# A change to a kernel

A Trainium2 kernel in Tile for eight cores. Each change is traced through the code before it is run; then its result is given, and at the end why.

## The inputs

From the reference program:

~~~python
D_MODEL = 1024
BATCH = 1
SEQ = 2048
DEPTH = 1
MIX_WIDTH = D_MODEL
CONV_WIDTH = MIX_WIDTH // 2
SGU_WIDTH = MIX_WIDTH - CONV_WIDTH
HEAD_DIM = 64
CONV_HEADS = CONV_WIDTH // HEAD_DIM
SGU_HEADS = SGU_WIDTH // HEAD_DIM
CONV_K = 3
CHUNK = 128
IN_COLS = 3 * CONV_WIDTH + 2 * SGU_WIDTH
D_FF = ((8 * D_MODEL // 3 + 255) // 256) * 256
N_MOD = 6
EPS = 1e-6
kernel_name = "hybrid_shortconv_chunked_sgu_adaln"
_first_inputs = setup_float32
_narrow_inputs = setup_float32
_drawn_inputs = setup_float32
def setup_float32(seed: int = 0) -> dict:
    key = jax.random.key(0)
    ks = jax.random.split(key, 20)
    f32 = jnp.float32
    nrm = lambda k, shape, scale: jax.random.normal(k, shape, f32) * scale
    gain = lambda k, shape: 1.0 + 0.02 * jax.random.normal(k, shape, f32)
    return {
        "x": nrm(ks[0], (BATCH, SEQ, D_MODEL), 1.0),
        "c": nrm(ks[1], (BATCH, D_MODEL), 1.0),
        "w_mod": nrm(ks[2], (DEPTH, D_MODEL, N_MOD * D_MODEL), D_MODEL ** -0.5),
        "b_mod": nrm(ks[3], (DEPTH, N_MOD * D_MODEL), 0.01),
        "norm_mix": gain(ks[4], (DEPTH, D_MODEL)),
        "w_in": nrm(ks[5], (DEPTH, D_MODEL, IN_COLS), D_MODEL ** -0.5),
        "conv_w": nrm(ks[6], (DEPTH, CONV_K, CONV_WIDTH), CONV_K ** -0.5),
        "v_norm": gain(ks[7], (DEPTH, SGU_WIDTH)),
        "w_s": nrm(ks[8], (DEPTH, SGU_HEADS, CHUNK, CHUNK), CHUNK ** -0.5),
        "b_s": gain(ks[9], (DEPTH, SGU_HEADS, CHUNK)),
        "out_norm_a": gain(ks[10], (DEPTH, CONV_WIDTH)),
        "out_norm_b": gain(ks[11], (DEPTH, SGU_WIDTH)),
        "w_out": nrm(ks[12], (DEPTH, MIX_WIDTH, D_MODEL), MIX_WIDTH ** -0.5),
        "norm_ffn": gain(ks[13], (DEPTH, D_MODEL)),
        "w_up": nrm(ks[14], (DEPTH, D_MODEL, 2 * D_FF), D_MODEL ** -0.5),
        "w_down": nrm(ks[15], (DEPTH, D_FF, D_MODEL), D_FF ** -0.5),
        "norm_final": gain(ks[16], (D_MODEL,)),
    }
def setup_float32(seed=0):
    import zlib
    import numpy as np
    out = dict(_first_inputs(seed))
    spreads = {}
    factors = {'b_mod': 3.433,
     'norm_mix': 3.884,
     'v_norm': 8.0,
     'b_s': 8.0,
     'out_norm_a': 7.032,
     'out_norm_b': 7.067,
     'norm_ffn': 4.388,
     'norm_final': 2.906}
    for name, (base, spread) in spreads.items():
        noise = np.random.default_rng([zlib.crc32(name.encode()), seed]).standard_normal(out[name].shape)
        drawn = base * np.exp(spread * noise) if base else spread * noise
        out[name] = __import__('jax').numpy.asarray(drawn.astype(out[name].dtype))
    for name, factor in factors.items():
        out[name] = (out[name] * factor).astype(out[name].dtype)
    return out
def setup_float32(seed=0):
    out = dict(_narrow_inputs(seed))
    wider = {'v_norm': 6.12, 'b_s': 4.27, 'out_norm_a': 3.33, 'out_norm_b': 3.36, 'norm_final': 3.24}
    for name, times in wider.items():
        mean = out[name].mean()
        out[name] = (mean + times * (out[name] - mean)).astype(out[name].dtype)
    return out
def setup_float32(seed=0):
    import zlib
    import numpy as np
    out = dict(_drawn_inputs(seed))
    spreads = {}
    factors = {}
    for name, (base, spread) in spreads.items():
        noise = np.random.default_rng([zlib.crc32(name.encode()), seed]).standard_normal(out[name].shape)
        drawn = base * np.exp(spread * noise) if base else spread * noise
        out[name] = __import__('jax').numpy.asarray(drawn.astype(out[name].dtype))
    for name, factor in factors.items():
        out[name] = (out[name] * factor).astype(out[name].dtype)
    return out
def setup_inputs():
    return {k: jnp.asarray(v).astype(jnp.bfloat16) for k, v in setup_float32(0).items()}
~~~

## The kernel

This version passes the check below.

~~~python
from contextlib import ExitStack
import numpy as np
import concourse.bass as bass
from concourse import mybir
from concourse.libnrt import PhysicalAddress
from concourse.replica_groups import get_dma_mask_from_physical, logical_to_physical_core_id
F32 = mybir.dt.float32
BF = mybir.dt.bfloat16
ALU = mybir.AluOpType
AF = mybir.ActivationFunctionType
ET = mybir.EngineType
D = 1024
R = 256
FF = 2816
NF = FF // 128
EPS = 1e-6
def input_shard_spec():
    eight = ("core_a", "core_b", "hbm")
    return {"c": (None, eight), "w_mod": (None, eight, None)}
def kernel(tc, ins, outs):
    with tc.manual_schedule(), ExitStack() as es:
        body(tc, ins, outs, es)
def body(tc, ins, outs, es):
    nc = tc.nc
    x = ins["x"][0]
    w_in, w_out = ins["w_in"][0], ins["w_out"][0]
    w_up, w_down = ins["w_up"][0], ins["w_down"][0]
    w_mod, b_mod = ins["w_mod"][0], ins["b_mod"][0]
    out = outs[0][0]
    V, S, G, T, SP = nc.vector, nc.scalar, nc.gpsimd, nc.tensor, nc.sync
    cnp = np.zeros((128, 256), np.float32)
    cnp[:, :128] = (np.arange(128)[:, None] % 64 == np.arange(128)[None, :] % 64)
    cnp[:, 128:] = (np.arange(128)[:, None] % 32 == np.arange(128)[None, :] % 32)
    cst_d = nc.inline_tensor(cnp, name="cst_tab")
    msk_d = nc.inline_tensor(
        (np.arange(8)[:, None] > 0).astype(np.float32) * np.ones((8, 128), np.float32), name="msk_tab"
    )
    gf_d = nc.dram_tensor("gf_row", [D], BF)
    cp = es.enter_context(tc.tile_pool(name="cst", bufs=1))
    wp = es.enter_context(tc.tile_pool(name="w", bufs=11))
    tp = es.enter_context(tc.tile_pool(name="tmp", bufs=3))
    pp = es.enter_context(tc.psum_pool(name="ps", bufs=6))
    ps2 = es.enter_context(tc.psum_pool(name="ps2", bufs=2))
    early = tc.tile_pool(name="early", bufs=1)
    ep = early.__enter__()
    def ps_tile(shape, dt, name):
        return pp.tile(shape, dt, tag="acc", name=name)
    def ps_small(shape, dt, name):
        return ps2.tile(shape, dt, tag="small", name=name)
    def after(later, earlier, why):
        tc.add_manual_dep(
            later.ins,
            earlier.ins.name,
            mybir.DependencyInfo(mybir.DependencyClass.Sync, mybir.DependencyReason.DATA),
            reason=why,
        )
    grp = [list(range(8))]
    ev1 = cp.tile([32, 512], BF, name="ev1")
    cc1 = ExitStack()
    cc = cc1.enter_context(tc.collective(replica_groups=grp, shared_outs=[ev1[:]], sems=1))
    cT = cp.tile([128, 1], BF, name="cT")
    SP.dma_start(cT[:], ins["c"][0].rearrange("(k p) -> p k", p=128), allow_slow_non_contiguous=True)
    wm1 = ep.tile([128, 2048], BF, name="wm1")
    SP.dma_start(wm1[:], w_mod[:, 0:2048])
    pid = SP.partition_id()
    row0 = pid * R
    xr = [ep.tile([128, D], BF, name=f"xr{b}") for b in range(2)]
    for b in range(2):
        SP.dma_start(xr[b][:], x[bass.ds(row0 + b * 128, 128), :])
    ident_b = cp.tile([128, 128], BF, name="identb")
    G.memset(ident_b[:], 0.0)
    G.affine_select(
        ident_b[:], ident_b[:], pattern=[[-1, 128]], compare_op=ALU.not_equal, fill=1.0, base=0, channel_multiplier=1
    )
    id32 = cp.tile([32, 8, 4], F32, name="id32")
    G.memset(id32[:], 0.0)
    G.affine_select(
        id32[:], id32[:], pattern=[[-4, 8], [-1, 4]], compare_op=ALU.not_equal, fill=1.0, base=0, channel_multiplier=1
    )
    warm = ep.tile([128, 512], BF, name="warm")
    V.memset(warm[:], 1.0)
    def pe_warm(n, name):
        wps = ps_small([128, 512], F32, name)
        for _ in range(n):
            T.matmul(wps[:], warm[:, 0:128], warm[:], start=True, stop=True)
    halff = cp.tile([128, 2], F32, name="halff")
    V.memset(halff[:], -0.5)
    onesc = cp.tile([128, 1], BF, name="onesc")
    V.memset(onesc[:], 1.0)
    def powm(dst, src):
        G.tensor_tensor(dst, src, halff[: dst.shape[0], : dst.shape[1]], ALU.pow)
    w_loads = []
    def throttled(ins_):
        if len(w_loads) >= 2:
            after(ins_, w_loads[-2], "keep the DMA queues short")
        w_loads.append(ins_)
    def wload(view, kk, name, split=1):
        t = wp.tile([128, 4096], BF, tag="w8", name=name)
        n = view.shape[1] * view.shape[2]
        tv = t[:, :n].rearrange("p (k c) -> p k c", k=kk)
        if split == 1:
            throttled(SP.dma_start(tv, view))
        return tv
    wiv = w_in.rearrange("(k p) c -> p k c", p=128)
    wov = w_out.rearrange("(k p) c -> p k c", p=128)
    wuv = w_up.rearrange("(k p) c -> p k c", p=128)
    wdv = w_down.rearrange("(k p) c -> p k c", p=128)
    wi_v = wload(wiv[:, :, 2048:2560], 8, "wi_v", split=2)
    vrA = ep.tile([56, 128], BF, name="vrA")
    SP.dma_start(vrA[0:48, :], b_mod.rearrange("(k p) -> k p", p=128))
    SP.dma_start(vrA[48:56, :], ins["norm_mix"].rearrange("o (k p) -> (o k) p", p=128))
    SP.dma_start(wi_v[:, 0:2, :], wiv[:, 0:2, 2048:2560])
    dmy = tp.tile([1, 2], F32, tag="dmy", name="dmy")
    S.activation(dmy[:], halff[0:1, :], AF.Gelu_apprx_tanh)
    cth = ep.tile([128, 1], F32, name="cth")
    S.activation(cth[:], cT[:], AF.Tanh, scale=0.5)
    chx = cp.tile([128, 1], F32, name="chx")
    V.tensor_scalar(chx[:], cT[:], 0.5, None, ALU.mult)
    cact = cp.tile([128, 1], BF, name="cact")
    V.scalar_tensor_tensor(cact[:], cth[:], 1.0, chx[:], ALU.add, ALU.mult)
    def matvec(dst, wm, base):
        for g in range(4):
            T.matmul(
                dst[32 * g : 32 * g + 32, :],
                cact[:, 0:1].to_broadcast([128, 32]),
                wm[:, base[g] : base[g] + 512],
                start=True,
                stop=True,
                tile_position=(0, 32 * g),
                skip_group_check=True,
            )
    sel4 = cp.tile([32, 4], BF, name="sel4")
    selr = cp.tile([32, 4], F32, name="selr")
    V.tensor_reduce(selr[:], id32[:].rearrange("p r g -> p g r"), mybir.AxisListType.X, ALU.add)
    V.tensor_copy(sel4[:], selr[:])
    def ev_gather(dst, ev, ntile, start):
        for q in range(ntile):
            T.matmul(
                dst[:, q, :], ev[:, q * 128 : (q + 1) * 128], sel4[:],
                start=start and q == 0, stop=True, skip_group_check=True,
            )
    ssx = cp.tile([128, 2, 2], F32, name="ssx")
    mpx = cp.tile([128, 2], F32, name="mpx")
    mex = cp.tile([128, 2], F32, name="mex")
    rx = cp.tile([128, 2], F32, name="rx")
    xn = [ep.tile([128, D], BF, name=f"xn{b}") for b in range(2)]
    xrp = [ps_tile([128, 8, 128], BF, f"xrp{b}") for b in range(2)]
    xnp = [[ps_tile([128, 4, 128], BF, f"xnp{b}{e}") for e in range(2)] for b in range(2)]
    xT = ep.tile([128, 8, R], BF, name="xT")
    def tr_xr(b):
        for k in range(8):
            T.transpose(xrp[b][:, k, :], xr[b][:, k * 128 : (k + 1) * 128], ident_b[:])
    def tr_xn(b):
        for k in range(8):
            T.transpose(xnp[b][k % 2][:, k // 2, :], xn[b][:, k * 128 : (k + 1) * 128], ident_b[:])
    def x_sq(b):
        XS = 384 if b == 0 else 640
        scr = tp.tile([128, D], BF, tag="scr", name=f"scr{b}")
        S.activation(scr[:, 0:XS], xr[b][:, 0:XS], AF.Square, accum_out=ssx[:, b, 0:1])
        V.scalar_tensor_tensor(
            scr[:, XS:D], xr[b][:, XS:D], 1.0, xr[b][:, XS:D], ALU.mult, ALU.mult, accum_out=ssx[:, b, 1:2]
        )
    def x_mean_pow(b):
        V.tensor_scalar(mpx[:, b : b + 1], ssx[:, b, 1:2], 1.0 / D, EPS, ALU.mult, ALU.add)
        V.scalar_tensor_tensor(
            mex[:, b : b + 1], ssx[:, b, 0:1], 1.0 / D, mpx[:, b : b + 1], ALU.mult, ALU.add
        )
        powm(rx[:, b : b + 1], mex[:, b : b + 1])
    def x_norm(b):
        V.tensor_scalar(xn[b][:], xr[b][:], rx[:, b : b + 1], None, ALU.mult)
    pe_warm(7, "warm0")
    m1p = ps_small([128, 512], F32, "m1p")
    matvec(m1p, wm1, [0, 512, 1024, 1536])
    m1 = cp.tile([128, 512], BF, name="m1")
    m1c = S.activation(m1[:], m1p[:], AF.Copy)
    inc = cc.remote_dma_broadcast_einops(ev1[:], m1[0:128:32, :], remote_sem=cc.sems[0], repeat="R p f -> S (R p) f")
    cc.wait_inc(cc.sems[0], inc, acquire=[ev1[:]])
    x_sq(0)
    x_mean_pow(0)
    for k0, k1 in ((2, 4), (4, 8)):
        l1 = SP.dma_start(wi_v[:, k0:k1, :], wiv[:, k0:k1, 2048:2560])
        after(l1, m1c, "the broadcast goes first")
    w_loads.append(l1)
    wi_u = wload(wiv[:, :, 1536:2048], 8, "wi_u")
    x_sq(1)
    tr_xr(0)
    pe_warm(3, "warm1")
    vtA = cp.tile([128, 56], F32, name="vtA")
    vpA = ps_small([128, 56], BF, "vpA")
    msp = ps_small([128, 4, 4], F32, "msp")
    T.transpose(vpA[:], vrA[:], ident_b[0:56, 0:56])
    for q in range(4):
        T.matmul(
            msp[:, q, :], vrA[0:16, :], ident_b[0:16, q:16:4], start=q == 0, stop=False, skip_group_check=True
        )
    tr_xr(1)
    x_norm(0)
    x_mean_pow(1)
    V.tensor_copy(vtA[:], vpA[:])
    nmT = vtA[:, 48:56]
    ev_gather(msp, ev1, 4, False)
    tr_xn(0)
    S.activation(xT[:, :, 0:128], xrp[0][:], AF.Copy)
    tri = cp.tile([128, 128], BF, name="tri")
    G.memset(tri[:], 1.0)
    G.affine_select(tri[:], tri[:], pattern=[[1, 128]], compare_op=ALU.is_ge, fill=0.0, base=0, channel_multiplier=-1)
    xh = ep.tile([2, D], BF, name="xh")
    prev = SP.snap((pid + 7) % 8)
    SP.dma_start(xh[:], x.rearrange("(r s) d -> r s d", s=R)[bass.ds(prev, 1), R - 2 : R, :].squeeze(0))
    mskt = cp.tile([128, 1], F32, name="mskt")
    SP.dma_start(mskt[:], msk_d[bass.ds(pid, 1), :].rearrange("a p -> p a"))
    wsr = ep.tile([128, 8, 128], BF, name="wsr")
    throttled(SP.dma_start(wsr[:], ins["w_s"][0].rearrange("h i j -> i h j")))
    vrB = ep.tile([32, 128], BF, name="vrB")
    SP.dma_start(vrB[0:8, :], ins["norm_ffn"].rearrange("o (k p) -> (o k) p", p=128))
    SP.dma_start(vrB[8:12, :], ins["out_norm_a"].rearrange("o (k p) -> (o k) p", p=128))
    SP.dma_start(vrB[12:16, :], ins["out_norm_b"].rearrange("o (k p) -> (o k) p", p=128))
    SP.dma_start(vrB[16:20, :], ins["v_norm"].rearrange("o (k p) -> (o k) p", p=128))
    SP.dma_start(vrB[20:32, :], ins["conv_w"][0].rearrange("j (k p) -> (j k) p", p=128))
    wi_c = wload(wiv[:, :, 512:1024], 8, "wi_c")
    bsb = cp.tile([128, 4, 128], BF, name="bsb")
    bsv = ins["b_s"][0].rearrange("(t two) i -> two t i", two=2)
    for two in range(2):
        SP.dma_start(bsb[64 * two : 64 * two + 64, :, :], bsv[two : two + 1].broadcast_to([64, 4, 128]))
    cst = cp.tile([128, 256], F32, name="cstt")
    SP.dma_start(cst[:], cst_d[:, :])
    ssel = {64: cst[:, 0:128], 32: cst[:, 128:256]}
    wi_h = wload(wiv[:, :, 1024:1536], 8, "wi_h")
    wm2 = ep.tile([128, 4096], BF, name="wm2")
    throttled(SP.dma_start(wm2[:], w_mod[:, 2048:6144]))
    wi_b = wload(wiv[:, :, 0:512], 8, "wi_b")
    wo_t = [None, None]
    for half in (1, 0):
        wo_t[half] = wload(wov[:, 4 * half : 4 * half + 4, :], 4, f"wo{half}")
    wu_t = []
    for g0 in range(0, 12, 4):
        wu_t.append(
            (
                wload(wuv[:, :, g0 * 128 : (g0 + 4) * 128], 8, f"wg{g0}"),
                wload(wuv[:, :, FF + g0 * 128 : FF + (g0 + 4) * 128], 8, f"wu{g0}"),
            )
        )
    nfb2 = cp.tile([128, 512], BF, name="nfb2")
    nfb4 = cp.tile([128, 256], BF, name="nfb4")
    s_m = cp.tile([128, 8], F32, name="s_m")
    V.scalar_tensor_tensor(
        s_m[:].rearrange("p (g q) -> p g q", g=2), msp[:, :, 2:4].rearrange("p q g -> p g q"), 1.0,
        nmT.rearrange("p (g q) -> p g q", g=2), ALU.add, ALU.mult,
    )
    sh_t = cp.tile([128, 8], F32, name="sh_m")
    V.tensor_copy(sh_t[:].rearrange("p (g q) -> p g q", g=2), msp[:, :, 0:2].rearrange("p q g -> p g q"))
    sh_m = sh_t[:, 0:8]
    hT = ep.tile([128, 8, R + 2], BF, name="hT")
    vn = ep.tile([128, 2, 512], BF, name="vn")
    ssv = cp.tile([128, 2], F32, name="ssv")
    pv = [ps_tile([128, 512], F32, f"pv{b}") for b in range(2)]
    def h_col(b, k):
        cb = slice(2 + b * 128, 130 + b * 128)
        src = xnp[b][k % 2][:, k // 2, :]
        if k % 2 == 1:
            S.activation(hT[:, k, cb], src, AF.Identity, scale=s_m[:, k : k + 1], bias=sh_m[:, k : k + 1])
        else:
            V.tensor_scalar(hT[:, k, cb], src, s_m[:, k : k + 1], sh_m[:, k : k + 1], ALU.mult, ALU.add)
    def v_mm(b, k):
        T.matmul(
            pv[b][:], hT[:, k, 2 + b * 128 : 130 + b * 128], wi_v[:, k, :], start=k == 0, stop=k == 7
        )
    for k in range(8):
        h_col(0, k)
        if k == 2:
            x_norm(1)
        v_mm(0, k)
        if k == 3:
            tr_xn(1)
    S.activation(xT[:, :, 128:256], xrp[1][:], AF.Copy)
    for k in range(8):
        h_col(1, k)
    scrh = tp.tile([128, D], BF, tag="scr", name="scrh")
    ssh = cp.tile([2, 1], F32, name="ssh")
    V.scalar_tensor_tensor(scrh[0:2, :], xh[:], 1.0, xh[:], ALU.mult, ALU.mult, accum_out=ssh[:])
    meh = cp.tile([2, 1], F32, name="meh")
    V.tensor_scalar(meh[:], ssh[:], 1.0 / D, EPS, ALU.mult, ALU.add)
    rh = cp.tile([2, 1], F32, name="rh")
    powm(rh[:], meh[:])
    xhn = ep.tile([2, D], BF, name="xhn")
    V.tensor_scalar(xhn[:], xh[:], rh[:, 0:1], None, ALU.mult)
    for k in range(8):
        v_mm(1, k)
    cc1.close()
    ev2 = ep.tile([32, 1024], BF, name="ev2")
    cc2 = ExitStack()
    cc = cc2.enter_context(tc.collective(replica_groups=grp, shared_outs=[ev2[:]], sems=1))
    vg = []
    for b in range(2):
        vgt = tp.tile([128, 512], BF, tag="vg", name=f"vg{b}")
        S.activation(vgt[:], pv[b][:], AF.Gelu_apprx_tanh)
        vg.append(vgt)
        sq = tp.tile([128, 512], BF, tag="vsq", name=f"vsq{b}")
        S.activation(sq[:], vg[b][:], AF.Square, accum_out=ssv[:, b : b + 1])
    wsT = ep.tile([128, 8, 128], BF, name="wsT")
    wsp = ps_tile([128, 8, 128], BF, "wsp")
    gu = ep.tile([128, 4, R], BF, name="gu")
    def u_tile(t):
        pu = ps_tile([128, R], F32, f"pu{t}")
        for k in range(8):
            T.matmul(pu[:], wi_u[:, k, t * 128 : (t + 1) * 128], hT[:, k, 2:], start=k == 0, stop=k == 7)
        return pu
    pus = [u_tile(0)]
    for h in range(8):
        T.transpose(wsp[:, h, :], wsr[:, h, :], ident_b[:])
    V.tensor_tensor(wsT[:], wsp[:], tri[:].unsqueeze(1).to_broadcast([128, 8, 128]), ALU.mult)
    mev = cp.tile([128, 2], F32, name="mev")
    V.tensor_scalar(mev[:], ssv[:], 1.0 / 512, EPS, ALU.mult, ALU.add)
    rv = cp.tile([128, 2], F32, name="rv")
    powm(rv[:], mev[:])
    pus.append(u_tile(1))
    ph = ps_small([128, 8, 2], BF, "xhp")
    for k in range(8):
        T.transpose(ph[:, k, :], xhn[:, k * 128 : (k + 1) * 128], ident_b[0:2, 0:2])
    t1 = cp.tile([128, 8, 2], F32, name="hh1")
    V.tensor_tensor(t1[:], ph[:], s_m[:].unsqueeze(2).to_broadcast([128, 8, 2]), ALU.mult)
    t2 = cp.tile([128, 8, 2], F32, name="hh2")
    V.tensor_tensor(t2[:], t1[:], sh_m.unsqueeze(2).to_broadcast([128, 8, 2]), ALU.add)
    V.tensor_scalar(hT[:, :, 0:2], t2[:], mskt[:, 0:1], None, ALU.mult)
    vpB = ps_small([128, 32], BF, "vpB")
    T.transpose(vpB[:], vrB[:], ident_b[0:32, 0:32])
    vt = cp.tile([128, 32], F32, name="vt")
    V.tensor_copy(vt[:], vpB[:])
    nfT, gaT, gbT, gvT = vt[:, 0:8], vt[:, 8:12], vt[:, 12:16], vt[:, 16:20]
    def cwT(j, k):
        return vt[:, 20 + j * 4 + k : 21 + j * 4 + k]
    for b in range(2):
        V.tensor_scalar(vn[:, b, :], vg[b][:], rv[:, b : b + 1], None, ALU.mult)
    pus.append(u_tile(2))
    pus.append(u_tile(3))
    for t in range(4):
        S.activation(gu[:, t, :], pus[t][:], AF.Gelu_apprx_tanh)
    S.activation(dmy[:], halff[0:1, :], AF.Silu)
    yb = ep.tile([128, 4, R], BF, name="yb")
    ya = ep.tile([128, 4, R], BF, name="ya")
    cv = ep.tile([128, 4, R], BF, name="cv")
    yn = ep.tile([128, 8, R], BF, name="yn")
    css, sqb, czs = [], [], []
    def mix(t):
        pm = ps_tile([128, 2, 128], F32, f"pm{t}")
        for b in range(2):
            for hh in range(2):
                T.matmul(
                    pm[64 * hh : 64 * hh + 64, b, :],
                    vn[:, b, t * 128 + 64 * hh : t * 128 + 64 * hh + 64],
                    wsT[:, 2 * t + hh, :],
                    start=b == 0,
                    stop=b == 1,
                    tile_position=(0, 64 * hh),
                    skip_group_check=True,
                )
        tm = tp.tile([128, 2, 128], BF, tag="tm", name=f"tm{t}")
        V.scalar_tensor_tensor(
            tm[:], pm[:], gvT[:, t : t + 1], bsb[:, t : t + 1, :].to_broadcast([128, 2, 128]), ALU.mult, ALU.add
        )
        G.tensor_tensor(yb[:, t, :], tm[:].rearrange("p b i -> p (b i)"), gu[:, t, :], ALU.mult)
    def sq_yb(t):
        sq = tp.tile([128, R], BF, tag="ysq", bufs=4, name=f"ysqb{t}")
        S.activation(sq[:], yb[:, t, :], AF.Square)
        sqb.append(sq)
    def c_tile(t):
        pc = ps_tile([128, R + 2], F32, f"pc{t}")
        for k in range(8):
            T.matmul(pc[:], wi_c[:, k, t * 128 : (t + 1) * 128], hT[:, k, :], start=k == 0, stop=k == 7)
        cs = tp.tile([128, R + 2], BF, tag="cs", bufs=4, name=f"cs{t}")
        S.activation(cs[:], pc[:], AF.Copy)
        css.append(cs)
    def h_tile(t):
        phh = ps_tile([128, R + 2], F32, f"phc{t}")
        for k in range(8):
            T.matmul(phh[:], wi_h[:, k, t * 128 : (t + 1) * 128], hT[:, k, :], start=k == 0, stop=k == 7)
        z = tp.tile([128, R + 2], BF, tag="z", name=f"z{t}")
        V.tensor_tensor(z[:], phh[:], css[t][:], ALU.mult)
        c0 = tp.tile([128, R], F32, tag="c0", name=f"c0{t}")
        S.activation(c0[:], z[:, 0:R], AF.Copy, scale=cwT(0, t))
        c1 = tp.tile([128, R], F32, tag="c1", name=f"c1{t}")
        if t == 3:
            V.scalar_tensor_tensor(c1[:], z[:, 1 : R + 1], cwT(1, t), c0[:], ALU.mult, ALU.add)
            c01 = c1
        else:
            S.activation(c1[:], z[:, 1 : R + 1], AF.Copy, scale=cwT(1, t))
            c01 = tp.tile([128, R], F32, tag="c01", name=f"c01{t}")
            G.tensor_tensor(c01[:], c0[:], c1[:], ALU.add)
        czs.append((z, c01))
    def conv_tail(t):
        z, c01 = czs[t]
        V.scalar_tensor_tensor(cv[:, t, :], z[:, 2 : R + 2], cwT(2, t), c01[:], ALU.mult, ALU.add)
    c_tile(0)
    c_tile(1)
    for t in range(4):
        mix(t)
    c_tile(2)
    sq_yb(0)
    c_tile(3)
    for t in range(1, 4):
        sq_yb(t)
    h_tile(0)
    h_tile(1)
    m2 = ep.tile([128, 1024], BF, name="m2")
    for hf in range(2):
        m2p = ps_tile([128, 512], F32, f"m2p{hf}")
        matvec(m2p, wm2, [g * 1024 + hf * 512 for g in range(4)])
        if hf == 0:
            V.tensor_copy(m2[:, hf * 512 : hf * 512 + 512], m2p[:])
        else:
            S.activation(m2[:, hf * 512 : hf * 512 + 512], m2p[:], AF.Copy)
    inc = cc.remote_dma_broadcast_einops(ev2[:], m2[0:128:32, :], remote_sem=cc.sems[0], repeat="R p f -> S (R p) f")
    cc.wait_inc(cc.sems[0], inc, acquire=[ev2[:]])
    cc2.close()
    spb = ps_small([128, 2], F32, "ssyb")
    for b in range(2):
        for t in range(4):
            T.matmul(spb[:, b : b + 1], sqb[t][:, b * 128 : (b + 1) * 128], onesc[:], start=t == 0, stop=t == 3)
    meb = cp.tile([128, 2], F32, name="meyb")
    V.tensor_scalar(meb[:], spb[:], 1.0 / 512, EPS, ALU.mult, ALU.add)
    rrb = cp.tile([128, 2], BF, name="ryb")
    powm(rrb[:], meb[:])
    conv_tail(0)
    h_tile(2)
    conv_tail(1)
    h_tile(3)
    bpb = []
    def yb_bcast():
        bpb.append(ps_small([128, R], BF, "rbypb"))
        for b in range(2):
            T.transpose(bpb[0][:, b * 128 : (b + 1) * 128], rrb[:, b : b + 1].to_broadcast([128, 128]), ident_b[:])
    def yn_b(t):
        V.scalar_tensor_tensor(yn[:, 4 + t, :], yb[:, t, :], gbT[:, t : t + 1], bpb[0][:], ALU.mult, ALU.mult)
    halves = [slice(0, 128), slice(128, 256)]
    rra = [cp.tile([128, 1], BF, name=f"rya{b}") for b in range(2)]
    sqa = [[], []]
    def b_pair(b, q, mid=None):
        rs = halves[b]
        pb = ps_tile([128, 2, 128], F32, f"pb{b}{q}")
        for i in range(2):
            t = 2 * q + i
            if i == 1 and mid is not None:
                mid()
            for k in range(8):
                T.matmul(
                    pb[:, i, :], wi_b[:, k, t * 128 : (t + 1) * 128], hT[:, k, 2 + b * 128 : 130 + b * 128],
                    start=(k == 0 and i == 0), stop=k == 7, skip_group_check=True,
                )
        V.tensor_tensor(ya[:, 2 * q : 2 * q + 2, rs], pb[:], cv[:, 2 * q : 2 * q + 2, rs], ALU.mult)
        sq = tp.tile([128, 2, 128], BF, tag="yaq", bufs=4, name=f"yaq{b}{q}")
        S.activation(sq[:], ya[:, 2 * q : 2 * q + 2, rs], AF.Square)
        sqa[b].append(sq)
    def a_stat(b):
        sp = ps_small([128, 1], F32, f"ssya{b}")
        for t in range(4):
            T.matmul(sp[:], sqa[b][t // 2][:, t % 2, :], onesc[:], start=t == 0, stop=t == 3)
        me = cp.tile([128, 1], F32, name=f"meya{b}")
        V.tensor_scalar(me[:], sp[:], 1.0 / 512, EPS, ALU.mult, ALU.add)
        powm(rra[b][:], me[:])
    bpa = [None, None]
    def a_bcast(b):
        bpa[b] = ps_small([128, 128], BF, f"rbya{b}")
        T.transpose(bpa[b][:], rra[b][:, 0:1].to_broadcast([128, 128]), ident_b[:])
    def a_norm(b, ts=range(4)):
        rs = halves[b]
        for t in ts:
            V.scalar_tensor_tensor(yn[:, t, rs], ya[:, t, rs], gaT[:, t : t + 1], bpa[b][:], ALU.mult, ALU.mult)
    conv_tail(2)
    b_pair(0, 0)
    conv_tail(3)
    yb_bcast()
    yn_b(0)
    b_pair(0, 1)
    yn_b(1)
    b_pair(1, 0)
    yn_b(2)
    m2t = ps_small([128, 8, 4], F32, "m2t")
    def mid():
        ev_gather(m2t, ev2, 8, True)
        yn_b(3)
    b_pair(1, 1, mid)
    a_stat(0)
    mod2 = cp.tile([128, 32], F32, name="mod2")
    V.tensor_tensor(
        mod2[:].rearrange("p (g q) -> p g q", g=4), m2t[:].rearrange("p q g -> p g q"),
        vtA[:, 16:48].rearrange("p (g q) -> p g q", g=4), ALU.add,
    )
    gmT, shf = mod2[:, 0:8], mod2[:, 8:16]
    s_f = cp.tile([128, 8], F32, name="s_f")
    V.scalar_tensor_tensor(s_f[:], mod2[:, 16:24], 1.0, nfT, ALU.add, ALU.mult)
    gfT = cp.tile([128, 8], BF, name="gfT")
    V.tensor_copy(gfT[:], mod2[:, 24:32])
    gfb = cp.tile([128, D], BF, name="gfb")
    S.dma_start(gf_d[:].rearrange("(k p) -> p k", p=128), gfT[:], allow_slow_non_contiguous=True)
    x1T = cp.tile([128, 8, R], BF, name="x1T")
    h2T = cp.tile([128, 8, R], BF, name="h2T")
    bank = [[0, 0, 1, 1, 2, 2, 3, 3], [0, 0, 1, 1, 2, 2, 3, 3]]
    slot = [[0, 1, 0, 1, 0, 1, 0, 1], [0, 1, 0, 1, 0, 1, 0, 1]]
    po = [[None] * 4, [None] * 4]
    r1 = [cp.tile([128, 1], BF, name=f"r1{b}") for b in range(2)]
    sq1 = [[], []]
    def o_yb(b, cs_):
        for c in cs_:
            bk = bank[b][c]
            if po[b][bk] is None:
                po[b][bk] = ps_tile([128, bank[b].count(bk), 128], F32, f"po{b}{bk}")
            for k in range(4):
                T.matmul(
                    po[b][bk][:, slot[b][c], :], wo_t[1][:, k, c * 128 : (c + 1) * 128], yn[:, 4 + k, halves[b]],
                    start=(slot[b][c] == 0 and k == 0), stop=False, skip_group_check=True,
                )
    def o_ya(b, cs_):
        rs = halves[b]
        for c in cs_:
            dst = po[b][bank[b][c]][:, slot[b][c], :]
            for k in range(4):
                T.matmul(
                    dst, wo_t[0][:, k, c * 128 : (c + 1) * 128], yn[:, k, rs],
                    start=False, stop=k == 3, skip_group_check=True,
                )
    def x1_tile(b, c):
        rs = halves[b]
        V.scalar_tensor_tensor(
            x1T[:, c, rs], po[b][bank[b][c]][:, slot[b][c], :], gmT[:, c : c + 1], xT[:, c, rs], ALU.mult, ALU.add
        )
        if c % 2 == 1:
            sq = tp.tile([128, 2, 128], BF, tag="xsq", bufs=8, name=f"xsq{b}{c}")
            S.activation(sq[:], x1T[:, c - 1 : c + 1, rs], AF.Square)
            sq1[b].append(sq)
    def x1_stat(b):
        sp = ps_small([128, 1], F32, f"ssx1{b}")
        for q in range(4):
            for i in range(2):
                T.matmul(sp[:], sq1[b][q][:, i, :], onesc[:], start=(q == 0 and i == 0), stop=(q == 3 and i == 1))
        me = cp.tile([128, 1], F32, name=f"me1{b}")
        V.tensor_scalar(me[:], sp[:], 1.0 / D, EPS, ALU.mult, ALU.add)
        powm(r1[b][:], me[:])
    bp1 = [None, None]
    def x1_bcast(b):
        bp1[b] = ps_small([128, 128], BF, f"rb1p{b}")
        T.transpose(bp1[b][:], r1[b][:, 0:1].to_broadcast([128, 128]), ident_b[:])
    def h2_half(b):
        rs = halves[b]
        rbs = tp.tile([128, 128], BF, tag="rbs", bufs=2, name=f"rbs{b}")
        V.tensor_copy(rbs[:], bp1[b][:])
        xqs = []
        for q in range(4):
            xq = tp.tile([128, 2, 128], BF, tag="xq", bufs=4, name=f"xq{b}{q}")
            V.tensor_tensor(
                xq[:], x1T[:, 2 * q : 2 * q + 2, rs], rbs[:].unsqueeze(1).to_broadcast([128, 2, 128]), ALU.mult
            )
            xqs.append(xq)
        for c in range(8):
            src, dst = xqs[c // 2][:, c % 2, :], h2T[:, c, rs]
            if c in (1, 3, 5):
                S.activation(dst, src, AF.Identity, scale=s_f[:, c : c + 1], bias=shf[:, c : c + 1])
            else:
                eng = G if c in (4, 6) else V
                eng.tensor_scalar(dst, src, s_f[:, c : c + 1], shf[:, c : c + 1], ALU.mult, ALU.add)
    o_yb(0, range(0, 2))
    a_bcast(0)
    a_norm(0)
    o_yb(0, range(2, 6))
    a_stat(1)
    o_yb(0, range(6, 8))
    o_ya(0, range(0, 4))
    for c in range(4):
        x1_tile(0, c)
    a_bcast(1)
    o_ya(0, range(4, 8))
    for c in range(4, 8):
        x1_tile(0, c)
    a_norm(1, range(0, 3))
    o_yb(1, range(0, 5))
    x1_stat(0)
    a_norm(1, range(3, 4))
    o_yb(1, range(5, 8))
    o_ya(1, range(0, 1))
    x1_bcast(0)
    h2_half(0)
    o_ya(1, range(1, 3))
    o_ya(1, range(3, 8))
    for c in range(8):
        x1_tile(1, c)
    act = None
    def ffn_mm(j, pgu, rs, parts=(0, 1)):
        cs = slice((j % 4) * 128, (j % 4) * 128 + 128)
        for i in parts:
            w = wu_t[j // 4][i]
            for k in range(8):
                T.matmul(pgu[:, i, rs], w[:, k, cs], h2T[:, k, rs], start=k == 0, stop=k == 7)
    def ffn_act(j, pgu, rs, n):
        sg = tp.tile([128, R], BF, tag="sg", name=f"sg{j}_{n}")
        S.activation(sg[:, rs], pgu[:, 0, rs], AF.Silu)
        V.tensor_tensor(act[:, j, rs], pgu[:, 1, rs], sg[:, rs], ALU.mult)
    full = slice(0, 256)
    NSPLIT = 6
    pgs = [ps_tile([128, 2, R], F32, f"pgu{j}") for j in range(NSPLIT)]
    ffn_mm(0, pgs[0], halves[0])
    ffn_mm(1, pgs[1], halves[0])
    ffn_mm(2, pgs[2], halves[0])
    x1_stat(1)
    ffn_mm(3, pgs[3], halves[0])
    x1_bcast(1)
    h2_half(1)
    ffn_mm(4, pgs[4], halves[0])
    ffn_mm(5, pgs[5], halves[0])
    for j in range(NSPLIT):
        ffn_mm(j, pgs[j], halves[1])
    early.__exit__(None, None, None)
    lp = es.enter_context(tc.tile_pool(name="late", bufs=1, reuse_waits="tile"))
    act = lp.tile([128, NF, R], BF, name="act")
    for j in range(NSPLIT):
        ffn_act(j, pgs[j], full, 0)
    S.dma_start(gfb[:], gf_d[:].rearrange("(o d) -> o d", o=1).broadcast_to([128, D]))
    nfv = ins["norm_final"].rearrange("(o d) -> o d", o=1)
    for two in range(2):
        SP.dma_start(nfb2[64 * two : 64 * two + 64, :], nfv[:, two * 512 : two * 512 + 512].broadcast_to([64, 512]))
    for g in range(4):
        SP.dma_start(nfb4[32 * g : 32 * g + 32, :], nfv[:, g * 256 : g * 256 + 256].broadcast_to([32, 256]))
    for g0 in range(12, NF, 4):
        n = min(4, NF - g0)
        wu_t.append(
            (
                wload(wuv[:, :, g0 * 128 : (g0 + n) * 128], 8, f"wg{g0}"),
                wload(wuv[:, :, FF + g0 * 128 : FF + (g0 + n) * 128], 8, f"wu{g0}"),
            )
        )
    wd_t = []
    for g0 in range(0, NF, 4):
        n = min(4, NF - g0)
        wd_t.append(wload(wdv[:, g0 : g0 + n, :], n, f"wd{g0}"))
    pieces = [(64, 0), (64, 64), (64, 128), (32, 192), (32, 224)]
    recv = [lp.tile([128, 8, D * n // 128], BF, name=f"recv{i}") for i, (n, _) in enumerate(pieces)]
    def wd_scale(j):
        if j < NF:
            V.tensor_tensor(wd_t[j // 4][:, j % 4, :], wd_t[j // 4][:, j % 4, :], gfb[:], ALU.mult)
    for j in range(NSPLIT, NF):
        pgu = ps_tile([128, 2, R], F32, f"pgu{j}")
        ffn_mm(j, pgu, full)
        ffn_act(j, pgu, full, 0)
        if j >= 14:
            wd_scale(2 * (j - 14))
            wd_scale(2 * (j - 14) + 1)
    for j in range(16, NF):
        wd_scale(j)
    cc = es.enter_context(tc.collective(replica_groups=grp, shared_outs=[r_[:] for r_ in recv], sems=len(pieces)))
    def send(i):
        n, r0 = pieces[i]
        ng = 128 // n
        opv = out.rearrange("(r s p) (g f) -> s g p r f", r=8, p=n, g=ng)[r0 // n]
        engs = [SP, S] if i == len(pieces) - 1 else [SP]
        for arm in tc.SwitchCoreId([ET.Pool] + [e.engine for e in engs], n=128):
            me = arm.logical % 8
            dst = logical_to_physical_core_id(arm.logical - me, arm.node_id_4)
            if me != 0:
                pa = PhysicalAddress.from_phys(dst, node_id=arm.node_id_4)
                cc.remote_dma(
                    recv[i][:, me, :],
                    recv[i][:, 0, :],
                    remote_sem=cc.sems[i],
                    pid=pa.pnc,
                    routing_id=pa.rid,
                    dma_engine_mask=get_dma_mask_from_physical(arm.pa.phys, dst),
                )
            else:
                total = 0
                for r in range(1, 8):
                    src = logical_to_physical_core_id(arm.logical + r, arm.node_id_4)
                    total += bin(get_dma_mask_from_physical(src, dst)).count("1")
                cc.wait_entry_barrier(synchronizes=[recv[i][:]])
                cc.wait_inc(cc.sems[i], total, acquire=[recv[i][:]])
                for g in range(ng):
                    engs[g % len(engs)].dma_start(opv[g], recv[i][n * g : n * g + n])
    nfg = {64: nfb2, 32: nfb4}
    def piece_mm(i):
        n, r0 = pieces[i]
        ng, w = 128 // n, D * n // 128
        rows = slice(r0, r0 + n)
        pd_ = ps_tile([128, w], F32, f"pdp{i}")
        for c in range(w // 128):
            for g in range(ng):
                T.matmul(
                    pd_[n * g : n * g + n, c * 128 : (c + 1) * 128], x1T[:, g * w // 128 + c, rows], ident_b[:],
                    start=c == 0, stop=False, tile_position=(0, n * g), skip_group_check=True,
                )
        for j in range(NF):
            for g in range(ng):
                T.matmul(
                    pd_[n * g : n * g + n, :], act[:, j, rows], wd_t[j // 4][:, j % 4, g * w : g * w + w],
                    start=False, stop=j == NF - 1, tile_position=(0, n * g), skip_group_check=True,
                )
            if j == 6 and i > 0:
                piece_out(i - 1)
        sq = tp.tile([128, w], BF, tag="vsq", name=f"fsqp{i}")
        ssp = cp.tile([128, 1], F32, name=f"ssp{i}")
        S.activation(sq[:], pd_[:], AF.Square, accum_out=ssp[:])
        held[i] = (pd_, ssp)
    held = {}
    epst = cp.tile([128, 1], F32, name="epst")
    V.memset(epst[:], EPS)
    S.activation(dmy[:], halff[0:1, :], AF.Sqrt, scale=-1.0)
    def piece_out(i):
        n, r0 = pieces[i]
        ng, w = 128 // n, D * n // 128
        pd_, ssp = held[i]
        sst = ps_small([128, 1], F32, f"sst{i}")
        for g in range(ng):
            T.matmul(
                sst[n * g : n * g + n, :], ssel[n][:, 0:n], ssp[:], start=True, stop=True,
                tile_position=(0, n * g), skip_group_check=True,
            )
        rms = cp.tile([128, 1], F32, name=f"rms{i}")
        S.activation(rms[:], sst[:], AF.Sqrt, scale=1.0 / D, bias=epst[:, 0:1])
        rr = cp.tile([128, 1], F32, name=f"rfp{i}")
        V.reciprocal(rr[:], rms[:])
        V.scalar_tensor_tensor(recv[i][:, 0, :], pd_[:], rr[:, 0:1], nfg[n][:], ALU.mult, ALU.mult)
        send(i)
    for i in range(len(pieces)):
        piece_mm(i)
    piece_out(len(pieces) - 1)
~~~

## The check

Each version is built for the chip and then run in the instruction-level simulator with its race detector on. The run must end, and the outputs must be finite and agree with the reference within bounds. A version can fail by a data race, a semaphore race, a deadlock, NaN or inf, wrong values, a read of memory that it has not written, or a refusal by the build. The simulator fills memory that was never written with NaN and refuses most reads of bytes that still belong to an earlier tile. Tile gives a tile its slot at its first write; tiles of one tag take their slots in the order in which the code first writes them, while other ready work may be reordered; a deadlock over slots is found when the kernel is built.

## Change 1, to the kernel above

~~~diff
--- before.py
+++ after.py
@@ -210,7 +210,7 @@
     mskt = cp.tile([128, 1], F32, name="mskt")
     SP.dma_start(mskt[:], msk_d[bass.ds(pid, 1), :].rearrange("a p -> p a"))
     wsr = ep.tile([128, 8, 128], BF, name="wsr")
-    throttled(SP.dma_start(wsr[:], ins["w_s"][0].rearrange("h i j -> i h j")))
+    throttled(SP.dma_start(wsr[:], ins["w_s"][0].rearrange("h (a e) j -> (h a) e j", e=8)))
     vrB = ep.tile([32, 128], BF, name="vrB")
     SP.dma_start(vrB[0:8, :], ins["norm_ffn"].rearrange("o (k p) -> (o k) p", p=128))
     SP.dma_start(vrB[8:12, :], ins["out_norm_a"].rearrange("o (k p) -> (o k) p", p=128))
@@ -223,7 +223,6 @@
     for two in range(2):
         SP.dma_start(bsb[64 * two : 64 * two + 64, :, :], bsv[two : two + 1].broadcast_to([64, 4, 128]))
     cst = cp.tile([128, 256], F32, name="cstt")
-    SP.dma_start(cst[:], cst_d[:, :])
     ssel = {64: cst[:, 0:128], 32: cst[:, 128:256]}
     wi_h = wload(wiv[:, :, 1024:1536], 8, "wi_h")
     wm2 = ep.tile([128, 4096], BF, name="wm2")
@@ -308,7 +307,10 @@
     pus = [u_tile(0)]
     for h in range(8):
         T.transpose(wsp[:, h, :], wsr[:, h, :], ident_b[:])
-    V.tensor_tensor(wsT[:], wsp[:], tri[:].unsqueeze(1).to_broadcast([128, 8, 128]), ALU.mult)
+    V.tensor_tensor(
+        wsT[:].rearrange("j h (a e) -> j e h a", e=8), wsp[:].rearrange("j e (h a) -> j e h a", h=8),
+        tri[:].rearrange("j (a e) -> j e a", e=8).unsqueeze(2).to_broadcast([128, 8, 8, 16]), ALU.mult,
+    )
     mev = cp.tile([128, 2], F32, name="mev")
     V.tensor_scalar(mev[:], ssv[:], 1.0 / 512, EPS, ALU.mult, ALU.add)
     rv = cp.tile([128, 2], F32, name="rv")
@@ -477,9 +479,9 @@
     m2t = ps_small([128, 8, 4], F32, "m2t")
     def mid():
         ev_gather(m2t, ev2, 8, True)
+        a_stat(0)
         yn_b(3)
     b_pair(1, 1, mid)
-    a_stat(0)
     mod2 = cp.tile([128, 32], F32, name="mod2")
     V.tensor_tensor(
         mod2[:].rearrange("p (g q) -> p g q", g=4), m2t[:].rearrange("p q g -> p g q"),
@@ -613,6 +615,7 @@
     for j in range(NSPLIT):
         ffn_act(j, pgs[j], full, 0)
     S.dma_start(gfb[:], gf_d[:].rearrange("(o d) -> o d", o=1).broadcast_to([128, D]))
+    SP.dma_start(cst[:], cst_d[:, :])
     nfv = ins["norm_final"].rearrange("(o d) -> o d", o=1)
     for two in range(2):
         SP.dma_start(nfb2[64 * two : 64 * two + 64, :], nfv[:, two * 512 : two * 512 + 512].broadcast_to([64, 512]))
~~~

### Trace

1. The diff, hunk by hunk.
 - The `wsr` load: same 128x8x128 BF tile, new partition order `(h a)` with e=8.
 - The early `cst` load on SP is removed.
 - The `wsT` product on V reads `wsp` (PSUM, tag "acc") and `tri` through 3-free-dim views.
 - `a_stat(0)` moves from after `b_pair(1, 1, mid)` into `mid`, before `yn_b(3)`; it uses pool `ps2`, tag "small", bufs=2.
 - The `cst` load reappears on SP after the `gfb` broadcast.

2. `w_s` source: h has stride 16384, a has 8*128=1024, and 16*1024=16384, so `(h a)` merges to one dim of 128 with step 1024. Each partition p=16h+a gets rows i=8a+e, e=0..7, in all 1024 contiguous elements. The tile is [128, 8, 128] on both sides. Shapes agree.

3. Does the transposed data reach the right place? `T.transpose(wsp[:, h, :], wsr[:, h, :], ...)` now has the loop index acting as e, so wsp[j, e, 16h+a] = w_s[h, 8a+e, j]. The output view puts (j, e, h, a) at wsT[j, h, 8a+e]. For e=0, h=0, a=0: i=0. Middle e=3, h=4, a=5: partition 69 of the load, i=43, head 4. Last e=7, h=7, a=15: partition 127, i=127. All are the old wsT[j, h, i].

4. Mask: `tri` as j e a gives tri[j, 8a+e], with a zero step over h, giving [128, 8, 8, 16]. That is the same i>=j mask. Each operand has three free dims, and the Trainium skill describes the tensor_tensor layout as three 3-D patterns, read here as free dims besides the partition. One input is in PSUM and the other in SBUF; the output is SBUF, so strided bf16 writes avoid the narrow PSUM rule. `mix` reads `wsT[:, 2 * t + hh, :]` afterwards, with unchanged layout. This hunk closes.

5. `cst`: who writes before the first read? `ssel` only takes slices; the first reading instruction is the `sst` matmul in `piece_out(0)`, called inside `piece_mm(1)`. The new DMA is traced well before, and the tracked dependency makes the matmul wait for it. Its first write now follows `early.__exit__`, but it lives in `cp`, as `gfb` and `nfb2` do, which have their first writes there too. No reader is left earlier.

6. `a_stat(0)` in `mid`: are its inputs there? `sqa[0]` holds two tiles, appended by `b_pair(0, 0)` and `b_pair(0, 1)`; the tag "yaq" has bufs=4 and the fourth is written after `mid`. Data is available. `rra[0]` is next read by `a_bcast(0)`, later.

7. Slots of "small": two bufs, each one bank. The "acc" pool has the other six of the eight banks. First writes in order near here: `ssyb`, then `rbypb` in `yb_bcast()`, then `m2t` in `ev_gather`, then `ssya0` in `a_stat(0)`. `ssyb` has been read by the `meb` tensor_scalar, so `rbypb` and `m2t` hold the two slots once `ev_gather` is issued.

8. Which holder is free when `ssya0` is first written? `rbypb` is read by `yn_b(0)`, `yn_b(1)`, `yn_b(2)` and `yn_b(3)`. Before the change `mid` issued `yn_b(3)` first, so its release came ahead of `a_stat(0)`. Now `yn_b(3)` is traced after `a_stat(0)`. The other holder, `m2t`, is read by `V.tensor_tensor(mod2...)`, after `b_pair(1, 1, mid)` returns. Neither is released yet.

9. Does V get past that point? In V's order: `V.tensor_scalar(me[:], sp[:], ...)` of `a_stat(0)`, then `yn_b(3)`, then the `ya` product, then `mod2`. The tensor_scalar needs the four T matmuls into `sp`; the first of those needs a slot; the slot needs `yn_b(3)` or `mod2` on V; both stand behind the tensor_scalar. The Trainium skill states the VectorE queue is strict FIFO. The cycle closes: T waits for V, V waits for T.

10. Could reordering break it? `yn_b(3)` depends on `rbypb`, `yb` and `gbT` only, so a free scheduler could lift it. But the kernel runs in `with tc.manual_schedule()`, whose name and use fix the written order on each engine; no line permits the lift. A little doubt remains on that alone.

11. Weighing: the `w_s` relayout and the later `cst` load close on their own lines. The moved `a_stat(0)` demands a third "small" tile while both slots are held by tiles whose last readers follow it on V. That cycle does not depend on timing, and the builder's slot check would meet it before any simulation. The forecast is a deadlock over slots, found when the kernel is built.

Verdict before the run: it deadlocks (chance of passing: 5 in 100).

### Result

The version deadlocked.

~~~text
concourse.bass_interp.DeadlockException: Deadlock detected!
Tile ssya0_715 (needed by I-716, InstMatmult from kernel.py::458) is waiting for a slot of tag 'small' of pool 'ps2' (bufs=2); all of that tag's slots are held by m2t_697, rbypb_651.
Tile wg16_1232 (needed by I-1233, InstDMACopy from kernel.py::102) is waiting for a slot of tag 'w8' of pool 'w' (bufs=11); all of that tag's slots are held by wg0_281, wg12_1228, wg4_285, wg8_289, wi_b_275, wo0_279, wo1_277, wu0_283, wu12_1230, wu4_287, wu8_291.
If the tiles on a line above must be live at the same time, raise bufs= for their tag or give some of them another tag.
Core 0, ins I-717, InstMatmult from kernel.py::458 deadlocked waiting for instruction I-716, InstMatmult from kernel.py::458 to start in instruction I-717
Core 0, ins I-718, InstMatmult from kernel.py::458 deadlocked waiting for instruction I-717, InstMatmult from kernel.py::458 to start in instruction I-718
Core 0, ins I-721, InstTensorScalarPtr from kernel.py::460 deadlocked waiting for instruction I-719, InstMatmult from kernel.py::458 to complete in instruction I-721
Core 0, ins I-722, InstTensorTensor from kernel.py::91 deadlocked waiting for instruction I-721, InstTensorScalarPtr from kernel.py::460 to complete in instruction I-722
Core 0, ins I-723, InstTensorScalarPtr from kernel.py::435 deadlocked waiting for instruction I-721, InstTensorScalarPtr from kernel.py::460 to start in instruction I-723
Core 0, ins I-724, InstMatmult from kernel.py::447 deadlocked waiting for instruction I-719, InstMatmult from kernel.py::458 to start in instruction I-724
Core 0, ins I-725, InstMatmult from kernel.py::447 deadlocked waiting for instruction I-724, InstMatmult from kernel.py::447 to start in instruction I-725
Core 0, ins I-726, InstMatmult from kernel.py::447 deadlocked waiting for instruction I-725, InstMatmult from kernel.py::447 to start in instruction I-726
[cut]
~~~

## Trying a fix

Steps 7 to 9 found this fault: `ssya0_715` finds both "small" slots held by `m2t_697` and `rbypb_651`, and I-723, the last `yn_b(3)`, stands behind I-721. `yn_b(3)` placed ahead of `a_stat(0)` within `mid` keeps the early statistic without a third buffer.

~~~diff
--- before.py
+++ after.py
@@ -480,6 +480,6 @@
     def mid():
         ev_gather(m2t, ev2, 8, True)
+        yn_b(3)
         a_stat(0)
-        yn_b(3)
     b_pair(1, 1, mid)
     mod2 = cp.tile([128, 32], F32, name="mod2")
~~~

`yn_b(3)` needs nothing from `a_stat(0)`, so it frees the slot of `rbypb` and `ssya0` can take it while `m2t` stays live. The eight-bank total is unchanged. The wait for `wg16` likely follows from the stalled readers of the weights. The remaining risk is a fault hidden in the new `wsT` views or the later `cst` load, neither of which has yet been run; both hold on their lines. Chance of passing: 92 in 100.

The patched version passed the check.

The run confirms the cause: with `yn_b(3)` ahead of `a_stat(0)` the check passes; the patched version was not run on a chip. The patch cures the fault for the check. The statistic stays in `mid`, but its first matmul, and the `pb` matmuls after it, now wait on T for `yn_b(3)`. By the code, placing `a_stat(0)` ahead of `ev_gather` would also do; that is untested.

## Why change 1 failed

The rule comes from the message: a third tile of a two-slot tag waits until a holder is released, and under `tc.manual_schedule()` instructions on one engine start in written order. In the original kernel `yn_b(3)` stood ahead of everything in `a_stat(0)`, so one holder could always be released first. The `wg16` line is likely a consequence: later readers of the `w8` tiles, `wi_b` among them, are stuck.

On a chip. The build stops while the instructions are being ordered, so no program exists and nothing reaches a chip.

The trace in hindsight. The forecast of the trace was right, by the right cause. Step 9 decided it, after steps 7 and 8 named the two holders. Step 10 left a little doubt about `tc.manual_schedule()`; the message settles it, since I-723 waits for I-721 to start. Step 4 rests on a reading of the three 3-D patterns as free dims besides the partition; the patched version keeps that product and passes, so the doubt closes for this check. The `w_s` order in steps 2 and 3 and the later `cst` load in step 5 are in the same passing run, though no run tested either alone.

To carry over. When the first write of a tile moves earlier under a manual schedule and all slots of its tag are then held, list the tiles that hold them. Check that all remaining uses of at least one of them can finish without waiting for the first write of the new tile or for anything that waits for that write.
